# A change to a kernel

A Trainium2 kernel in Tile. Each change is traced through the code before it is run; then its result is given, and at the end why.

## The inputs

From the reference program:

~~~python
D_MODEL = 1024
BATCH = 1
SEQ = 512
DEPTH = 1
CTX_LEN = 256
GRID_W = 64
ROPE_BASE = 10000.0
NORM_EPS = 1e-6
DA_HEADS = 4
DA_QK_DIM = 64
DA_V_DIM = 2 * DA_QK_DIM
DA_WIDTH = DA_HEADS * DA_V_DIM
Q_BLOCK = 128
GLA_HEADS = 4
GLA_K_DIM = 64
GLA_V_DIM = 128
GLA_WIDTH = GLA_HEADS * GLA_V_DIM
GLA_GATE_RANK = 16
GLA_GATE_TAU = 16.0
GLA_CHUNK = 64
MIX_WIDTH = DA_WIDTH + GLA_WIDTH
IN_PROJ_SIZES = (DA_HEADS * 2 * DA_QK_DIM, DA_HEADS * 2 * DA_QK_DIM, DA_WIDTH,
                 GLA_HEADS * GLA_K_DIM, GLA_HEADS * GLA_K_DIM, GLA_WIDTH, GLA_WIDTH,
                 GLA_GATE_RANK, GLA_GATE_RANK)
IN_PROJ_DIM = sum(IN_PROJ_SIZES)
N_GROUPS = 4
EXPERTS_PER_GROUP = 8
N_EXPERTS = N_GROUPS * EXPERTS_PER_GROUP
TOP_K = 2
EXPERT_HIDDEN = 512
DISPATCH_BLOCK = 128
DEPTH_2 = 2
N_BRANCHES = 3
NA_HEADS = 8
NA_HEAD_DIM = 64
NA_WIDTH = NA_HEADS * NA_HEAD_DIM
NA_WIN_H = 8
NA_WIN_W = 16
GM_GROUPS = 4
GM_CHUNK = 128
GM_GROUP_DIM = 128
MLA_HEADS = 8
MLA_Q_RANK = 256
def setup_inputs(seed=0):
    out = dict(first_inputs(seed))
    for name, value in second_inputs(seed + 1).items():
        if name != "x":
            out[name + "_2"] = value
    return out
def setup_inputs(seed=0):
    import zlib
    import numpy as np
    out = dict(_drawn_inputs(seed))
    spreads = {}
    factors = {'norm_mix_g': 7.044,
     'norm_ffn_g': 3.747,
     'da_lambda': 8.0,
     'da_subln_g': 8.0,
     'gla_gate_b': 5.829,
     'gla_norm_g': 8.0,
     'router_group_b': 8.0,
     'router_expert_b': 7.042,
     'final_norm_g': 2.71,
     'ctx_2': 3.259,
     'g_norm1_2': 8.0,
     'g_norm2_2': 4.594,
     'na_q_gain_2': 8.0,
     'na_k_gain_2': 8.0,
     'na_rpb_2': 34.104,
     'gm_ln_g_2': 8.0,
     'gm_ln_b_2': 8.0,
     'gm_b_s_2': 8.0,
     'mla_cq_gain_2': 8.0,
     'mla_ckv_gain_2': 8.0,
     'mla_q_gain_2': 8.0,
     'mla_k_gain_2': 8.0}
    for name, (base, spread) in spreads.items():
        noise = np.random.default_rng([zlib.crc32(name.encode()), seed]).standard_normal(out[name].shape)
        drawn = base * np.exp(spread * noise) if base else spread * noise
        out[name] = jnp.asarray(drawn.astype(out[name].dtype))
    for name, factor in factors.items():
        out[name] = (out[name] * factor).astype(out[name].dtype)
    return out
~~~

## The kernel

This version passes the check below. Parts that the changes do not touch are left out, as marked.

~~~python
import math
from contextlib import ExitStack, contextmanager
import concourse.bass as bass
import concourse.tile as tile
from concourse import mybir
from concourse._compat import with_exitstack
F32 = mybir.dt.float32
F32R = mybir.dt.float32r
I32 = mybir.dt.int32
AF = mybir.ActivationFunctionType
OP = mybir.AluOpType
AX = mybir.AxisListType
P = 128
D = 1024
KD = 8
EPS = 1e-6
NE = 32
CAP = 64
LAMBDA_INIT = 0.8 - 0.6 * math.exp(-0.3 * 0)
class Heap:
    def __init__(self, tc, st, tag, n2, n3, nw):
        self.pool = st.enter_context(tc.tile_pool(name="heap" + tag, bufs=1))
        self.n2, self.n3, self.nw = n2, n3, nw
    def t2(self, name, dt=F32):
        return self.pool.tile([P, 512], dt, name=name, tag="t2", bufs=self.n2)
    def t3(self, name, dt=F32):
        return self.pool.tile([P, 768], dt, name=name, tag="t3", bufs=self.n3)
    def w8(self, name, dt=F32):
        return self.pool.tile([P, 2048], dt, name=name, tag="w8", bufs=self.nw)
    def many(self, count, n, name, dt=F32):
        per = 512 // n
        out = []
        for i in range(0, count, per):
            t = self.t2(f"{name}{i}", dt)
            out += [t[:, j * n:(j + 1) * n] for j in range(min(per, count - i))]
        return out
class Gen:
    def __init__(self, ctx, tc, A, out, parts):
        self.ctx, self.tc, self.nc, self.A, self.out, self.parts = ctx, tc, tc.nc, A, out, parts
        self.cp = ctx.enter_context(tc.tile_pool(name="consts", bufs=1))
        self.sp = ctx.enter_context(tc.tile_pool(name="smalls", bufs=1))
        self.pm = ctx.enter_context(tc.tile_pool(name="psum", bufs=1, space=bass.MemoryType.PSUM))
        self.uid = 0
    def nm(self, s):
        self.uid += 1
        return f"{s}_{self.uid}"
    def mm(self, name="mm"):
        return self.pm.tile([P, 512], F32, name=self.nm(name), tag="mm", bufs=4)
    def dd(self, name="dd"):
        return self.pm.tile([P, 1024], F32, name=self.nm(name), tag="dd", bufs=2)
    def small(self, n, name="s", dt=F32, bufs=6):
        return self.sp.tile([P, n], dt, name=self.nm(name), tag=f"{name}{n}", bufs=bufs)
    def const(self, name, shape=None, dt=F32):
        src = self.A[name]
        t = self.cp.tile(list(src.shape) if shape is None else shape, dt, name=name + "_sb")
        self.nc.sync.dma_start(t, src)
        return t
    def copy_act(self, out, in_, scale=1.0):
        self.nc.scalar.activation(out, in_, AF.Copy, scale=scale)
    def split(self, hi, lo, src):
        self.nc.scalar.activation(hi, src, AF.Copy)
        self.nc.vector.tensor_tensor(lo, src, hi.bitcast(F32), op=OP.subtract)
    def load_split(self, src, name="w"):
        raw = self.H.w8(self.nm(name + "r"))
        self.nc.sync.dma_start(raw, src)
        hi, lo = self.H.w8(self.nm(name + "h"), F32R), self.H.w8(self.nm(name + "l"), F32R)
        self.split(hi, lo, raw)
        return hi, lo
    def mm3(self, out, pairs):
        mm, n = self.nc.tensor.matmul, len(pairs)
        for i, ((ah, al), (bh, bl)) in enumerate(pairs):
            mm(out, ah, bh, start=i == 0, stop=False)
            mm(out, ah, bl, start=False, stop=False)
            mm(out, al, bh, start=False, stop=i == n - 1)
    def rsqrt(self, out, ss, inv_n, tmp):
        nc = self.nc
        v, y, t = tmp
        nc.vector.tensor_scalar(v, ss, inv_n, EPS, op0=OP.mult, op1=OP.add)
        nc.scalar.activation(y, v, AF.Ln)
        nc.scalar.activation(y, y, AF.Exp, scale=-0.5)
        nc.vector.tensor_tensor(t, y, y, op=OP.mult)
        nc.vector.scalar_tensor_tensor(t, t, -0.5, v, op0=OP.mult, op1=OP.mult)
        nc.vector.scalar_tensor_tensor(out, t, 1.5, y, op0=OP.add, op1=OP.mult)
    def rsqrt_s(self, ss, cols, inv_n):
        r = self.small(cols, "rs")
        self.rsqrt(r, ss, inv_n, [self.small(cols, "rst") for _ in range(3)])
        return r
    def sumsq(self, tiles, n):
        nc = self.nc
        ps = self.mm("ss")
        for i, x in enumerate(tiles):
            sq = self.H.t2(self.nm("sq"))[:, :n]
            if i % 2:
                nc.vector.tensor_tensor(sq, x, x, op=OP.mult)
            else:
                nc.scalar.activation(sq, x, AF.Square)
            nc.tensor.matmul(ps[:, :n], self.ones, sq, start=i == 0, stop=i == len(tiles) - 1)
        return ps[:, :n]
    def rms_bcast(self, tiles, n, inv_n):
        ss = self.sumsq(tiles, n)
        r = self.H.t2(self.nm("r"))[:, :n]
        self.rsqrt(r, ss, inv_n, [self.H.t2(self.nm("rt"))[:, :n] for _ in range(3)])
        return r
    def norm_mod(self, xs, a, b, n, name, parts=True):
        nc = self.nc
        r = self.rms_bcast(xs, n, 1.0 / D)
        if parts:
            hi, lo = self.H.many(KD, n, name + "h", F32R), self.H.many(KD, n, name + "l", F32R)
        else:
            full = self.H.many(KD, n, name)
        for k in range(KD):
            t = self.H.t2(self.nm("nt"))[:, :n]
            nc.vector.tensor_tensor(t, xs[k], r, op=OP.mult)
            h = self.H.t2(self.nm("nh"))[:, :n] if parts else full[k]
            nc.scalar.activation(h, t, AF.Identity, bias=b[:, k:k + 1], scale=a[:, k:k + 1])
            if parts:
                self.split(hi[k], lo[k], h)
        return (hi, lo) if parts else full
    def load_x(self, src, n, name):
        xs = self.H.many(KD, n, name)
        for k in range(KD):
            self.nc.sync.dma_start(xs[k], src[k])
        return xs
    def mods(self, cc, w, b, n_groups=3, name="mod"):
# ... lines 125 to 131 left out
        s = self.cp.tile([P, KD, 32], F32, name=name + "s")
# ... lines 133 to 135 left out
        bt = self.cp.tile([P, 48], F32, name=name + "b")
        nc.sync.dma_start(bt, b)
        mod = self.cp.tile([P, 48, 2], F32, name=name)
        for g in range(n_groups):
# ... lines 140 to 149 left out
            for q in range(4):
                nc.tensor.transpose(pt[:, q * P:(q + 1) * P], sb[:, q * P:(q + 1) * P], self.ident)
            nc.vector.tensor_tensor(
                mod[:, g * 16:(g + 1) * 16, :].rearrange("p (j q) c -> p j q c", j=4),
                pt.rearrange("p (q j x) -> p j q x", q=4, j=4)[:, :, :, 0:2],
                bt[:, g * 16:(g + 1) * 16].rearrange("p (j q) -> p j q", j=4)[:, :, :, None].to_broadcast([P, 4, 4, 2]),
                op=OP.add)
        return mod
    def gain1(self, g, mod, sc, c, name):
        t = self.cp.tile([P, KD], F32, name=name)
        self.nc.vector.scalar_tensor_tensor(t, mod[:, sc * 8:sc * 8 + 8, c], 1.0, g, op0=OP.add, op1=OP.mult)
        return t
    def col(self, mod, i, c, name):
        t = self.cp.tile([P, KD], F32, name=name)
        self.nc.vector.tensor_copy(t, mod[:, i * 8:i * 8 + 8, c])
        return t
    def rows(self, ps, h, tok, w, n=256, off=0):
        wk = [(w[0][:, k * 256 + off:k * 256 + off + n], w[1][:, k * 256 + off:k * 256 + off + n]) for k in range(KD)]
        self.mm3(ps, [((tok(h[0][k]), tok(h[1][k])), wk[k]) for k in range(KD)])
    def colsT(self, ps, w, m, h, nk=KD, width=256):
        ws = [tuple(x[:, k * width + m * P:k * width + m * P + P] for x in w) for k in range(nk)]
        self.mm3(ps, [(ws[k], (h[0][k], h[1][k])) for k in range(nk)])
    def tr(self, out, in_):
        k = in_.shape[0]
        self.nc.tensor.transpose(out, in_, self.ident[:k, :k])
    def run(self):
        nc, tc = self.nc, self.tc
        self.ident = self.const("c_ident")
        self.ones = self.cp.tile([P, P], F32, name="ones")
        nc.vector.memset(self.ones, 1.0)
        dram = self.ctx.enter_context(tc.tile_pool(name="dram", bufs=1, space=bass.MemoryType.DRAM))
        self.xs_dram = [dram.tile([KD, P, 512], F32, name=f"xres{i}") for i in range(3)]
        self.ctx_dram = [dict(kna=dram.tile([2, 4, P, 256], F32, name=f"kna{i}"), vna=dram.tile([2, P, 512], F32, name=f"vna{i}"),
                              kml=dram.tile([2, 8, 96, 256], F32, name=f"kml{i}"), vml=dram.tile([2, P, 512], F32, name=f"vml{i}"))
                         for i in range(2)]
        self.v_dram = [dram.tile([512, 512], F32, name=f"vloc{i}") for i in range(2)]
        self.xctx_dram = dram.tile([KD, P, 256], F32, name="xctx")
        self.Xd = dram.tile([NE * CAP, D], F32, name="Xd")
        self.Yd = dram.tile([NE * CAP, D], F32, name="Yd")
        if "1" in self.parts:
            with ExitStack() as st:
                self.cp = st.enter_context(tc.tile_pool(name="consts_a", bufs=1))
                self.H = Heap(tc, st, "a", 52, 8, 6)
                self.front()
                self.moe()
        else:
            self.H = None
            self.xs_dram[0] = self.A["t_x"]
        with ExitStack() as st:
            self.cp = st.enter_context(tc.tile_pool(name="consts_c", bufs=1))
            self.H = Heap(tc, st, "c", 50, 9, 7)
            if "2" in self.parts:
                self.second()
            else:
                xs = self.load_x(self.xs_dram[0], 512, "xo")
                for k in range(KD):
                    nc.sync.dma_start(self.out[k], xs[k])
    def front(self):
        nc, A, H = self.nc, self.A, self.H
        nc = self.nc
        g1 = self.const("norm_mix_g")
        mod = self.mods(A["cc"], A["w_ada"], A["b_ada"], name="mod0")
        self.mod0 = mod
# ... lines 213 to 216 left out
        hc = self.norm_mod(self.load_x(A["ctxT"], 256, "cx"), a_c, b_c, 256, "hc")
        h = self.norm_mod(self.load_x(A["xT"], 512, "xx"), a_l, b_l, 512, "h")
        tok = lambda t: (lambda x: x[:, t * P:(t + 1) * P])
        W = A["w_in"]
        Mf, Mb, Msf, Msb = (self.const(n) for n in ("c_Mf", "c_Mb", "c_Msf", "c_Msb"))
        mkf, mkb = self.const("c_mkf", dt=I32), self.const("c_mkb", dt=I32)
        gg, sg = self.const("gla_norm_g"), self.const("da_subln_g")
        nc.vector.tensor_scalar(sg, sg, 1.0 - LAMBDA_INIT, None, op0=OP.mult)
        GK = H.many(6, 256, "gk")
        GV = [H.t2(f"gv{i}") for i in range(6)]
        src = [(h, t) for t in range(4)] + [(hc, t) for t in range(2)]
        w = self.load_split(W[0])
        for i, (hh, t) in enumerate(src):
            ps = self.mm()
            self.rows(ps[:, :256], hh, tok(t), w)
            self.copy_act(GK[i], ps[:, :256])
        for c in range(2):
            w = self.load_split(W[1 + c])
            for i, (hh, t) in enumerate(src):
                ps = self.mm()
                self.rows(ps[:, :256], hh, tok(t), w)
                nc.vector.tensor_copy(GV[i][:, c * 256:(c + 1) * 256], ps[:, :256])
        wl = self.cp.tile([P, KD * 32], F32, name="wlr")
        nc.sync.dma_start(wl, A["w_lr"])
        wlh, wll = self.cp.tile([P, KD * 32], F32R, name="wlrh"), self.cp.tile([P, KD * 32], F32R, name="wlrl")
        self.split(wlh, wll, wl)
        w2 = self.const("gla_w2")
        G = [H.t2(f"g{i}") for i in range(6)]
        for hh, n, base in ((h, 512, 0), (hc, 256, 4)):
# ... lines 246 to 269 left out
        S = {0: None, 1: None}
# ... lines 271 to 293 left out
        def decay(d, i):
            ps = self.mm("el")
            M = (Mf, Mb)[d]
            for t in range(2):
                nc.tensor.matmul(ps[:, t * 2:t * 2 + 2], G[i][:, d * 256 + t * P:d * 256 + (t + 1) * P], M[:, 128:130], start=True, stop=True)
            e = self.small(4, "el", bufs=16)
            nc.scalar.activation(e, ps[:, :4], AF.Exp)
            El[d, i] = e.rearrange("p (t c) -> p t c", c=2)[:, :, 0]
            return e
# ... lines 303 to 320 left out
        for i in range(4):
            po = self.dd("go")
            qd, sc = [], []
            for d in range(2):
                ps = self.mm("gb")
                M = (Mf, Mb)[d]
# ... lines 327 to 384 left out
        nlam = self.cp.tile([P, 1], F32, name="nlam")
        nc.vector.tensor_tensor(nlam, le[:, 1:2], le[:, 0:1], op=OP.subtract)
        nc.vector.tensor_scalar(nlam, nlam, -LAMBDA_INIT, None, op0=OP.add)
        V = [H.t2(f"dv{i}") for i in range(6)]
# ... lines 389 to 394 left out
        for hd in range(4):
# ... lines 396 to 414 left out
            for t in range(4):
                Pm, sums = [], []
                for m in range(2):
                    sl = slice(m * 64, m * 64 + 64)
                    s = self.dd("S")
                    for j in range(2):
                        q = (qh[sl, t * P:(t + 1) * P], ql[sl, t * P:(t + 1) * P])
                        self.mm3(s[:, j * 512:j * 512 + 384], [(q, (kh[sl, j * 384:(j + 1) * 384], kl[sl, j * 384:(j + 1) * 384]))])
                    p, sm = self.softmax(s.rearrange("p (j x) -> p j x", j=2)[:, :, :384], 768)
                    Pm.append(p)
                    sums.append(sm)
                r = self.small(2, "dr")
                nc.vector.reciprocal(r[:, 0:1], sums[0])
                nc.vector.reciprocal(r[:, 1:2], sums[1])
                nc.vector.tensor_tensor(r[:, 1:2], r[:, 1:2], nlam, op=OP.mult)
                nc.gpsimd.tensor_scalar(Pm[1], Pm[1], r[:, 1:2], None, op0=OP.mult)
                nc.vector.scalar_tensor_tensor(Pm[0], Pm[0], r[:, 0:1], Pm[1], op0=OP.mult, op1=OP.add)
                pt = self.transpose_p(Pm[0], 6)
                for kt in range(6):
                    nc.tensor.matmul(po[:, t * P:(t + 1) * P], V[kt][:, hd * P:(hd + 1) * P], pt[:, kt * P:(kt + 1) * P],
                                     start=kt == 0, stop=kt == 5)
            o = mix[hd] = H.t2(self.nm("mix"))
            self.copy_act(o, po)
            r = self.rms_bcast([o], 512, 1.0 / 128)
            nc.vector.scalar_tensor_tensor(o, o, sg[:, 0:1], r, op0=OP.mult, op1=OP.mult)
        mh, ml = H.many(8, 512, "mxh", F32R), H.many(8, 512, "mxl", F32R)
        for k in range(8):
            self.split(mh[k], ml[k], mix[k])
        X = self.load_x(A["xT"], 512, "xr")
        for c in range(4):
            w = self.load_split(A["w_out"][c])
            for m in range(2):
                ps = self.mm()
                self.colsT(ps, w, m, (mh, ml))
                i = 2 * c + m
                nc.vector.scalar_tensor_tensor(X[i], ps, self.gt1[:, i:i + 1], X[i], op0=OP.mult, op1=OP.add)
        self.X = X
    def silu(self, out, ps):
        nc = self.nc
        e = self.H.t2(self.nm("se"))
        nc.scalar.activation(e, ps, AF.Exp, scale=-1.0)
        nc.vector.tensor_scalar(e, e, 1.0, None, op0=OP.add)
        nc.vector.reciprocal(e, e)
        nc.vector.tensor_tensor(out, ps, e, op=OP.mult)
    def softmax(self, s, n):
        nc = self.nc
        m = self.small(1, "mx", bufs=24)
        nc.vector.tensor_reduce(m, s, axis=AX.XY if len(s.shape) == 3 else AX.X, op=OP.max, negate=True)
        p = (self.H.t3 if n > 512 else self.H.t2)(self.nm("p"))[:, :n]
        sm = self.small(1, "sm", bufs=24)
        po = p.rearrange("p (j x) -> p j x", j=s.shape[1]) if len(s.shape) == 3 else p
        nc.scalar.activation(po, s, AF.Exp, bias=m, accum_out=sm)
        return p, sm
    def transpose_p(self, p, nt):
# ... lines 469 to 471 left out
        for i, a in enumerate(range(0, nt, half)):
            ps = self.mm("tp")
            for j in range(half):
                self.tr(ps[:, j * P:(j + 1) * P], p[:, (a + j) * P:(a + j + 1) * P])
            if i % 2 == 0:
                self.copy_act(pt[:, a * P:(a + half) * P], ps[:, :half * P])
            else:
                nc.vector.tensor_copy(pt[:, a * P:(a + half) * P], ps[:, :half * P])
        return pt
    def moe(self):
        nc, A, H, tc = self.nc, self.A, self.H, self.tc
        g2 = self.const("norm_ffn_g")
        a2, b2 = self.gain1(g2, self.mod0, 4, 0, "a2l"), self.col(self.mod0, 3, 0, "b2l")
        X = self.X
        zt = H.w8("zeros")
        nc.gpsimd.memset(zt, 0.0)
        zeros = []
        for i in range(8):
            zeros.append(nc.gpsimd.dma_start(self.Xd[i * 256:(i + 1) * 256, :].rearrange("(p r) d -> p (r d)", p=P), zt))
        h2 = self.norm_mod(X, a2, b2, 512, "h2", parts=False)
        wr = self.const("w_router")
        br = self.const("b_router", [P, 36])
        lg = self.cp.tile([P, 4, 36], F32, name="lg")
        ps = self.mm("lg")
        for t in range(4):
            for k in range(KD):
                nc.tensor.matmul(ps[:, t * 36:(t + 1) * 36], h2[k][:, t * P:(t + 1) * P], wr[:, k, :], start=k == 0, stop=k == KD - 1)
        nc.vector.tensor_tensor(lg, ps[:, :144].rearrange("p (t c) -> p t c", t=4), br[:, None, :].to_broadcast([P, 4, 36]), op=OP.add)
        rows = [H.w8(self.nm("h2r")) for _ in range(2)]
        for t in range(4):
            for q in range(2):
                ps = self.mm("h2t")
                for j in range(4):
                    self.tr(ps[:, j * P:(j + 1) * P], h2[q * 4 + j][:, t * P:(t + 1) * P])
                o = (t % 2) * 1024 + q * 512
                if q:
                    nc.vector.tensor_copy(rows[t // 2][:, o:o + 512], ps)
                else:
                    self.copy_act(rows[t // 2][:, o:o + 512], ps)
        io8 = self.const("c_rev8")
        io4 = self.const("c_rev4")
        io32 = self.const("c_io32")
        tri = self.const("c_tri")
        ct = lambda shape, name: self.cp.tile([P] + shape, F32, name=name)
        tt, ts = nc.vector.tensor_tensor, nc.vector.tensor_scalar
        b3 = lambda ap, n: ap[:, :, None].to_broadcast([P, 4, n])
        def argmax(val, n, rev, name):
            mx, ix, oh = ct([4], name + "m"), ct([4], name + "i"), ct([4, n], name + "o")
            nc.vector.tensor_reduce(mx, val, axis=AX.X, op=OP.max)
            tt(oh, val, b3(mx, n), op=OP.is_ge)
            tt(oh, oh, rev[:, None, :].to_broadcast([P, 4, n]), op=OP.mult)
            nc.vector.tensor_reduce(ix, oh, axis=AX.X, op=OP.max)
            tt(oh, rev[:, None, :].to_broadcast([P, 4, n]), b3(ix, n), op=OP.is_equal)
            ts(ix, ix, -1.0, float(n), op0=OP.mult, op1=OP.add)
            return mx, ix, oh
        gm, gi, go = argmax(lg[:, :, 0:4], 4, io4, "ga")
        gx = ct([4, 4], "gx")
        tt(gx, lg[:, :, 0:4], b3(gm, 4), op=OP.subtract)
        nc.scalar.activation(gx, gx, AF.Exp)
        gw = ct([4], "gw")
        nc.vector.tensor_reduce(gw, gx, axis=AX.X, op=OP.add)
        nc.vector.reciprocal(gw, gw)
        eg, et = ct([4, 8], "eg"), ct([4, 8], "et")
        for g in range(4):
            o = eg if g == 0 else et
            tt(o, lg[:, :, 4 + 8 * g:12 + 8 * g], go[:, :, g:g + 1].to_broadcast([P, 4, 8]), op=OP.mult)
            if g:
                tt(eg, eg, et, op=OP.add)
        m1, i1, o1 = argmax(eg, 8, io8, "e1")
        e2 = ct([4, 8], "e2")
        nc.vector.scalar_tensor_tensor(e2, o1, -3.0e38, eg, op0=OP.mult, op1=OP.add)
        m2, i2, _ = argmax(e2, 8, io8, "e2")
        wt = ct([2, 4], "wt")
        tt(wt[:, 1], m2, m1, op=OP.subtract)
        nc.scalar.activation(wt[:, 1], wt[:, 1], AF.Exp)
        ts(wt[:, 0], wt[:, 1], 1.0, None, op0=OP.add)
        nc.vector.reciprocal(wt[:, 0], wt[:, 0])
        tt(wt[:, 0], wt[:, 0], gw, op=OP.mult)
        tt(wt[:, 1], wt[:, 1], wt[:, 0], op=OP.mult)
        eid = ct([2, 4], "eid")
        for j, i in enumerate((i1, i2)):
            nc.vector.scalar_tensor_tensor(eid[:, j], gi, 8.0, i, op0=OP.mult, op1=OP.add)
        oh = ct([2, 4, 32], "oh")
        for j in range(2):
            tt(oh[:, j], io32[:, None, :].to_broadcast([P, 4, 32]), b3(eid[:, j], 32), op=OP.is_equal)
        ob = ct([4, 32], "ob")
        tt(ob, oh[:, 0], oh[:, 1], op=OP.add)
        ps = self.mm("rk")
        for t in range(4):
            for u in range(t + 1):
                nc.tensor.matmul(ps[:, t * 32:(t + 1) * 32], tri if u == t else self.ones, ob[:, u, :], start=u == 0, stop=u == t)
        rank = ct([2, 4], "rank")
        for j in range(2):
            tt(oh[:, j], oh[:, j], ps[:, :128].rearrange("p (t e) -> p t e", t=4), op=OP.mult)
        nc.vector.tensor_reduce(rank, oh, axis=AX.X, op=OP.add)
        slot = ct([2, 4], "slot")
        nc.vector.scalar_tensor_tensor(slot, eid, float(CAP), rank, op0=OP.mult, op1=OP.add)
        idx = [[self.cp.tile([P, 1], I32, name=f"idx{j}{t}") for t in range(4)] for j in range(2)]
        for j in range(2):
            for t in range(4):
                nc.vector.tensor_copy(idx[j][t], slot[:, j, t:t + 1])
        sc = []
        for t in range(4):
            for j in range(2):
                s = nc.gpsimd.indirect_dma_start(
                    out=self.Xd[:, :], out_offset=bass.IndirectOffsetOnAxis(ap=idx[j][t][:, :1], axis=0),
                    in_=rows[t // 2][:, (t % 2) * 1024:(t % 2 + 1) * 1024], in_offset=None)
                for o in sc:
                    tc.declare_no_dep(s.ins, o.ins, reason="distinct rows")
                sc.append(s)
        x4 = lambda name: H.w8(self.nm(name))
        ys = []
        for pr in range(NE // 2):
            wg = [[None] * 2, [None] * 2]
            wu = [[None] * 2, [None] * 2]
            wd = [[None] * 2, [None] * 2]
            xb = H.w8(self.nm("xb"))
            nc.gpsimd.dma_start(xb[:, :1024], self.Xd[pr * P:(pr + 1) * P, :])
            xT = xb[:, 1024:]
            for q in range(2):
                ps = self.mm("xt")
                for j in range(4):
                    self.tr(ps[:, j * P:(j + 1) * P], xb[:, (q * 4 + j) * P:(q * 4 + j + 1) * P])
                if q:
                    nc.vector.tensor_copy(xT[:, q * 512:(q + 1) * 512], ps)
                else:
                    self.copy_act(xT[:, q * 512:(q + 1) * 512], ps)
            acc = []
            for nm, src in (("wg", A["expert_w_gate"]), ("wu", A["expert_w_up"])):
                ps = self.mm(nm)
                for half in range(2):
                    w = []
                    for e in range(2):
                        t = H.w8(self.nm(nm))
                        nc.sync.dma_start(t, src[2 * pr + e, half])
                        w.append(t)
                    for kk in range(4):
                        k = half * 4 + kk
                        for e in range(2):
                            nc.tensor.matmul(ps[64 * e:64 * e + 64, :], xT[:, k * P + 64 * e:k * P + 64 * e + 64],
                                             w[e][:, kk * 512:(kk + 1) * 512], start=k == 0, stop=k == KD - 1)
                acc.append(ps)
            hr = H.t2(self.nm("hr"))
            self.silu(hr, acc[0])
            nc.vector.tensor_tensor(hr, hr, acc[1], op=OP.mult)
            ps = self.mm("ht")
            for j in range(4):
                self.tr(ps[:, j * P:(j + 1) * P], hr[:, j * P:(j + 1) * P])
            hT = H.t2(self.nm("hT"))
            self.copy_act(hT, ps)
            py = [self.mm("py") for _ in range(2)]
            for half in range(2):
                w = []
                for e in range(2):
                    t = H.w8(self.nm("wd"))
                    nc.sync.dma_start(t, A["expert_w_down"][2 * pr + e, half])
                    w.append(t)
                for ff in range(2):
                    f = half * 2 + ff
                    for c in range(2):
                        for e in range(2):
                            nc.tensor.matmul(py[c][64 * e:64 * e + 64, :], hT[:, f * P + 64 * e:f * P + 64 * e + 64],
                                             w[e][:, ff * 1024 + c * 512:ff * 1024 + (c + 1) * 512], start=f == 0, stop=f == 3)
            yb = H.w8(self.nm("yb"))
            self.copy_act(yb[:, :512], py[0])
            nc.vector.tensor_copy(yb[:, 512:1024], py[1])
            ys.append(nc.gpsimd.dma_start(self.Yd[pr * P:(pr + 1) * P, :], yb[:, :1024]))
        yr = []
        for t in range(4):
            ab = H.w8(self.nm("ab"))
            for j in range(2):
                nc.gpsimd.indirect_dma_start(
                    out=ab[:, j * 1024:(j + 1) * 1024], out_offset=None, in_=self.Yd[:, :],
                    in_offset=bass.IndirectOffsetOnAxis(ap=idx[j][t][:, :1], axis=0))
            nc.scalar.activation(ab[:, 1024:], ab[:, 1024:], AF.Copy, scale=wt[:, 1, t:t + 1])
            nc.vector.scalar_tensor_tensor(ab[:, :1024], ab[:, :1024], wt[:, 0, t:t + 1], ab[:, 1024:], op0=OP.mult, op1=OP.add)
            yr.append(ab)
        for m in range(KD):
            ps = self.mm("yT")
            for t in range(4):
                self.tr(ps[:, t * P:(t + 1) * P], yr[t][:, m * P:(m + 1) * P])
            nc.vector.scalar_tensor_tensor(X[m], ps, self.gt2[:, m:m + 1], X[m], op0=OP.mult, op1=OP.add)
        gf = self.const("final_norm_g")
        r = self.rms_bcast(X, 512, 1.0 / D)
        for m in range(KD):
            nc.vector.scalar_tensor_tensor(X[m], X[m], gf[:, m:m + 1], r, op0=OP.mult, op1=OP.mult)
            nc.gpsimd.dma_start(self.xs_dram[0][m], X[m])
    def second(self):
        nc, A = self.nc, self.A
        self.rope_c, self.rope_s = self.const("c_rc"), self.const("c_rs")
        mods, gn1, gn2 = [], [], []
        for L in range(2):
            gn1.append(self.const(f"g_norm1_{L}"))
            gn2.append(self.const(f"g_norm2_{L}"))
            mods.append(self.mods(A["cc2"], A["w_mod"][L], A["b_mod"][L], name=f"mod2{L}"))
        for L in range(2):
            mod = mods[L]
            for c, n in ((1, 256), (0, 512)):
                last = L == 1
                kv_only = last and c == 1
                pre = f"{L}{c}"
                m = dict(a1=self.gain1(gn1[L], mod, 1, c, "a1" + pre), b1=self.col(mod, 0, c, "b1" + pre))
                if not kv_only:
                    m.update(g1=self.col(mod, 2, c, "g1" + pre), a2=self.gain1(gn2[L], mod, 4, c, "a2" + pre),
                             b2=self.col(mod, 3, c, "b2" + pre), g2=self.col(mod, 5, c, "g2" + pre))
                if c:
                    src = A["ctx2T"] if L == 0 else self.xctx_dram
                    dst = self.xctx_dram if L == 0 else None
                else:
                    src = self.xs_dram[L]
                    dst = self.out if last else self.xs_dram[1]
                self.path(L, n, m, src, dst, kv_only)
    def path(self, L, n, m, src, dst, kv_only):
        nc, A, H = self.nc, self.A, self.H
        T = n // P
        lat = n == 512
        W = A["w_in2"][L]
        sfx = f"_{L}"
        xs = self.load_x(src, n, "x2")
        h = self.norm_mod(xs, m["a1"], m["b1"], n, "h")
        del xs
        tok = lambda t: (lambda x: x[:, t * P:(t + 1) * P])
        nkeys = 768 if lat else 256
        kh = [H.t3(self.nm("nkh"), F32R) for _ in range(4)] if lat else H.many(4, 256, "nkh", F32R)
        kl = [H.t3(self.nm("nkl"), F32R) for _ in range(4)] if lat else H.many(4, 256, "nkl", F32R)
        self.qk_rows(h, T, W, 0, A["na_k_gain"][L], 1.0, [t[:, :n] for t in kh], [t[:, :n] for t in kl], "k")
        V = [H.t2(self.nm("nv")) for _ in range(T)]
# ... lines 699 to 768 left out
        gkv = self.cp.tile([P, 1], F32, name=self.nm("gkv"))
# ... lines 770 to 790 left out
        ps = self.mm()
# ... lines 792 to 796 left out
        if not kv_only:
            gcq = self.cp.tile([P, 2], F32, name=self.nm("gcq"))
# ... lines 799 to 810 left out
        gk96 = self.cp.tile([P, 96], F32, name=self.nm("gk96"))
        nc.sync.dma_start(gk96, A["mla_k_gain"][L])
        gq96 = self.cp.tile([P, 96], F32, name=self.nm("gq96"))
        nc.sync.dma_start(gq96, A["mla_q_gain"][L])
        kc = [self.cp.tile([P, 1], F32, name=self.nm("kc")) for _ in range(2)]
# ... lines 816 to 818 left out
        for half in range(2):
            wkv = self.load_split_part(A["mla_w_ukv"][L, half], 512)
            KR, VR = [H.t2(self.nm("mkr")) for _ in range(T)], H.many(T, 256, "mvr")
# ... lines 822 to 829 left out
            KR = [x[:, :384] for x in KR]
# ... lines 831 to 839 left out
            if not kv_only:
                wq = self.load_split_part(A["mla_w_uq"][L, half], 768)
                QR = [H.t2(self.nm("mqr")) for _ in range(T)]
# ... lines 843 to 906 left out
        ws = H.t2(self.nm("ws"))
# ... lines 908 to 944 left out
        acc = H.many(8, n, "acc")
# ... lines 946 to 970 left out
        X = self.load_x(src, n, "xr")
# ... lines 972 to 997 left out
        for k in range(KD):
            nc.gpsimd.dma_start(dst[k], X[k])
    def load_split_part(self, src, n):
        raw = self.H.w8(self.nm("pr"))[:, :n]
        self.nc.sync.dma_start(raw, src)
        hi, lo = self.H.w8(self.nm("ph"), F32R)[:, :n], self.H.w8(self.nm("pl"), F32R)[:, :n]
        self.split(hi, lo, raw)
        return hi, lo
    def split_gain(self, hi, lo, ps, g):
        self.nc.scalar.activation(hi, ps, AF.Copy, scale=g)
        self.nc.vector.scalar_tensor_tensor(lo, ps, g, hi.bitcast(F32), op0=OP.mult, op1=OP.subtract)
    def normalize(self, p, sm):
        r = self.small(1, "rn", bufs=24)
        self.nc.vector.reciprocal(r, sm)
        self.nc.vector.tensor_scalar(p, p, r, None, op0=OP.mult)
    def qk_rows(self, h, T, W, c0, gain, mul, hi, lo, name, blocks=False):
        nc, H = self.nc, self.H
        g = self.cp.tile([P, 1], F32, name=self.nm("g" + name))
# ... lines 1016 to 1046 left out
        nc, H = self.nc, self.H
# ... lines 1048 to 1053 left out
        tt = nc.vector.tensor_tensor
# ... lines 1055 to 1073 left out
@with_exitstack
def kernel_body(ctx: ExitStack, tc: tile.TileContext, A, out, parts="12"):
    Gen(ctx, tc, A, out, parts).run()
def layout(inp):
    import numpy as np
    f = np.float32
    A = {}
    ca = np.ascontiguousarray
    x = {k: np.asarray(v) for k, v in inp.items()}
    def tiles(v):
        return ca(v.reshape(-1, P).T)
    def chunks(w, cols):
        k, n = w.shape
        return ca(w.reshape(k // P, P, n // cols, cols).transpose(2, 1, 0, 3).reshape(n // cols, P, -1))
    def xT(v):
        return ca(v.T.reshape(KD, P, -1))
    def modw(w):
        return ca(w.reshape(KD, P, 3, 2048).transpose(2, 0, 1, 3))
# ... lines 1092 to 1096 left out
        A[n] = tiles(x[n][0])
# ... lines 1098 to 1114 left out
        A[n] = ca(x[n][0].reshape(NE, 2, 4, P, 512).transpose(0, 1, 3, 2, 4).reshape(NE, 2, P, 2048))
# ... lines 1116 to 1120 left out
    ws = []
# ... lines 1122 to 1127 left out
    for n in ("na_q_gain", "na_k_gain"):
        A[n] = ca(np.tile(x[n + "_2"], (1, 2))[:, :, None])
# ... lines 1130 to 1142 left out
        A[n] = np.stack([chunks(x[n + "_2"][i], 512) for i in range(2)])
# ... lines 1144 to 1149 left out
    for n in ("mla_q", "mla_k"):
        gn = x[n + "_gain_2"]
        A[n + "_gain"] = ca(np.broadcast_to(gn[:, None], (2, P, 96)))
        col = np.ones((2, P, 1), f)
        col[:, :64, 0] = gn[:, :64]
        A[n + "_gcol"] = col
# ... lines 1156 to 1160 left out
    A["ffn_w2"] = np.stack([np.stack([chunks(x["ffn_w2_2"][i][q * 1024:(q + 1) * 1024], 256) for q in range(4)]) for i in range(2)])
    A["c_ident"] = np.eye(P, dtype=f)
    i, j = np.arange(P)[None, :], np.arange(P)[:, None]
    one16 = f(1.0 / 16)
    mf = ((j <= i) * 1.0 - (j <= 63)) / 16
# ... lines 1166 to 1169 left out
    A["c_mkf"], A["c_mkb"] = (j <= i).astype(np.int32), (j >= i).astype(np.int32)
    tk = np.arange(512)
    pos = np.stack([tk // 64, tk % 64], -1).astype(f)
    def table(nf):
        inv = np.power(f(10000.0), -np.arange(nf, dtype=f) / f(nf)).astype(f)
        ang = (pos[:, :, None] * inv).astype(f)
        return np.cos(ang).astype(f), np.sin(ang).astype(f)
    cs, sn = table(16)
    dd = np.arange(64)
    ax, fr = dd // 32, dd % 16
    cosT, sinT = cs[:, ax, fr].T, sn[:, ax, fr].T
    cosT, sinT = np.tile(cosT, (2, 1)), np.tile(sinT, (2, 1))
    A["c_cosk"], A["c_sink"], A["c_cosq"], A["c_sinq"] = ca(cosT), ca(sinT), ca(cosT * f(0.125)), ca(sinT * f(0.125))
    rot = np.zeros((P, P), f)
    for m in range(P):
        if m % 32 < 16:
            rot[m + 16, m] = -1
        else:
            rot[m - 16, m] = 1
    A["c_rot"] = rot
    cs, sn = table(8)
    A["c_rc"], A["c_rs"] = (ca(v.reshape(4, P, 16).transpose(1, 0, 2)) for v in (cs, sn))
    rep = lambda v: ca(np.broadcast_to(np.asarray(v, f)[None], (P, len(v))))
    A["c_rev8"], A["c_rev4"], A["c_io32"] = rep(8 - np.arange(8)), rep(4 - np.arange(4)), rep(np.arange(32))
    A["c_tri"] = (j < i).astype(f)
    return A
def kernel(**inputs):
    import numpy as _np
    import concourse.bacc as _bacc
    import concourse.tile as _tile
    from concourse.bass_utils import run_bass_kernel_spmd as _run
    nc = _bacc.Bacc("TRN2", target_bir_lowering=False, num_devices=1)
    arrays, args = {}, {}
    for name, a in layout(inputs).items():
        arrays[f"in_{name}_dram"] = a
        args[name] = nc.dram_tensor(f"in_{name}_dram", a.shape, mybir.dt.from_np(a.dtype), kind="ExternalInput").ap()
    out = nc.dram_tensor("out_0_dram", (KD, P, 512), F32, kind="ExternalOutput").ap()
    with _tile.TileContext(nc) as tc:
        kernel_body(tc, args, out)
    r = _run(nc, [arrays], core_ids=[0])
    got = r.results[0]["out_0_dram"]
    return _np.ascontiguousarray(got.reshape(D, 512).T)[None]
~~~

## The check

Each version is built for the chip and then run in the instruction-level simulator with its race detector on. The run must end, and the outputs must be finite and agree with the reference within bounds. A version can fail by a data race, a semaphore race, a deadlock, NaN or inf, wrong values, a read of memory that it has not written, or a refusal by the build. The simulator fills memory that was never written with NaN and refuses most reads of bytes that still belong to an earlier tile. Tile gives a tile its slot at its first write; tiles of one tag take their slots in the order in which the code first writes them, while other ready work may be reordered; a deadlock over slots is found when the kernel is built.

## Change 1, to the kernel above

~~~diff
--- before.py
+++ after.py
@@ -16,6 +16,8 @@
 EPS = 1e-6
 NE = 32
 CAP = 64
+OVF = -(-(1024 - CAP) // CAP)
+MAXB = -(-(512 - CAP) // CAP)
 LAMBDA_INIT = 0.8 - 0.6 * math.exp(-0.3 * 0)
 class Heap:
     def __init__(self, tc, st, tag, n2, n3, nw):
@@ -185,7 +187,8 @@
         self.v_dram = [dram.tile([512, 512], F32, name=f"vloc{i}") for i in range(2)]
         self.xctx_dram = dram.tile([KD, P, 256], F32, name="xctx")
         self.Xd = dram.tile([NE * CAP, D], F32, name="Xd")
-        self.Yd = dram.tile([NE * CAP, D], F32, name="Yd")
+        self.Xo = dram.tile([OVF * CAP, D], F32, name="Xo")
+        self.Yd = dram.tile([(NE + OVF) * CAP, D], F32, name="Yd")
         if "1" in self.parts:
             with ExitStack() as st:
                 self.cp = st.enter_context(tc.tile_pool(name="consts_a", bufs=1))
@@ -449,9 +452,9 @@
                 i = 2 * c + m
                 nc.vector.scalar_tensor_tensor(X[i], ps, self.gt1[:, i:i + 1], X[i], op0=OP.mult, op1=OP.add)
         self.X = X
-    def silu(self, out, ps):
+    def silu(self, out, ps, rows=P):
         nc = self.nc
-        e = self.H.t2(self.nm("se"))
+        e = self.H.t2(self.nm("se"))[:rows]
         nc.scalar.activation(e, ps, AF.Exp, scale=-1.0)
         nc.vector.tensor_scalar(e, e, 1.0, None, op0=OP.add)
         nc.vector.reciprocal(e, e)
@@ -485,9 +488,10 @@
         X = self.X
         zt = H.w8("zeros")
         nc.gpsimd.memset(zt, 0.0)
-        zeros = []
-        for i in range(8):
-            zeros.append(nc.gpsimd.dma_start(self.Xd[i * 256:(i + 1) * 256, :].rearrange("(p r) d -> p (r d)", p=P), zt))
+        for i in range(NE * CAP // 256):
+            nc.gpsimd.dma_start(self.Xd[i * 256:(i + 1) * 256, :].rearrange("(p r) d -> p (r d)", p=P), zt)
+        for i in range(0, OVF * CAP, 192):
+            nc.gpsimd.dma_start(self.Yd[NE * CAP + i:NE * CAP + i + 192, :].rearrange("(p r) d -> p (r d)", p=96), zt[:96])
         h2 = self.norm_mod(X, a2, b2, 512, "h2", parts=False)
         wr = self.const("w_router")
         br = self.const("b_router", [P, 36])
@@ -560,31 +564,58 @@
         for t in range(4):
             for u in range(t + 1):
                 nc.tensor.matmul(ps[:, t * 32:(t + 1) * 32], tri if u == t else self.ones, ob[:, u, :], start=u == 0, stop=u == t)
-        rank = ct([2, 4], "rank")
+        cnt, end, nb = ct([32], "cnt"), ct([32], "end"), ct([32], "nb")
+        for t in range(4):
+            nc.tensor.matmul(ps[:, 128:160], self.ones, ob[:, t, :], start=t == 0, stop=t == 3)
+        nc.vector.tensor_copy(cnt, ps[:, 128:160])
+        rank, base, sl, over = ct([2, 4], "rank"), ct([2, 4], "base"), ct([2, 4], "sl"), ct([2, 4], "over")
+        ts(nb, cnt, float(CAP), None, op0=OP.is_gt)
+        for j in range(2, MAXB + 1):
+            nc.vector.scalar_tensor_tensor(nb, cnt, float(CAP * j), nb, op0=OP.is_gt, op1=OP.add)
+        nc.vector.tensor_copy(end, nb)
+        for sh in (1, 2, 4, 8, 16):
+            nx = ct([32], f"end{sh}")
+            nc.vector.tensor_copy(nx[:, :sh], end[:, :sh])
+            tt(nx[:, sh:], end[:, sh:], end[:, :32 - sh], op=OP.add)
+            end = nx
+        n_over = self.cp.tile([P, 1], I32, name="n_over")
+        nc.vector.tensor_copy(n_over, end[:, 31:32])
+        beg = ct([32], "beg")
+        tt(beg, end, nb, op=OP.subtract)
+        ohb = ct([2, 4, 32], "ohb")
         for j in range(2):
+            tt(ohb[:, j], oh[:, j], beg[:, None, :].to_broadcast([P, 4, 32]), op=OP.mult)
             tt(oh[:, j], oh[:, j], ps[:, :128].rearrange("p (t e) -> p t e", t=4), op=OP.mult)
         nc.vector.tensor_reduce(rank, oh, axis=AX.X, op=OP.add)
-        slot = ct([2, 4], "slot")
-        nc.vector.scalar_tensor_tensor(slot, eid, float(CAP), rank, op0=OP.mult, op1=OP.add)
+        nc.vector.tensor_reduce(base, ohb, axis=AX.X, op=OP.add)
+        ts(over, rank, float(CAP), None, op0=OP.is_ge)
+        nc.vector.scalar_tensor_tensor(sl, eid, float(CAP), rank, op0=OP.mult, op1=OP.add)
+        nc.vector.scalar_tensor_tensor(base, base, float(CAP), rank, op0=OP.mult, op1=OP.add)
+        ts(base, base, float((NE - 1) * CAP), None, op0=OP.add)
+        tt(base, base, sl, op=OP.subtract)
+        tt(base, base, over, op=OP.mult)
+        tt(sl, sl, base, op=OP.add)
         idx = [[self.cp.tile([P, 1], I32, name=f"idx{j}{t}") for t in range(4)] for j in range(2)]
         for j in range(2):
             for t in range(4):
-                nc.vector.tensor_copy(idx[j][t], slot[:, j, t:t + 1])
-        sc = []
-        for t in range(4):
-            for j in range(2):
-                s = nc.gpsimd.indirect_dma_start(
-                    out=self.Xd[:, :], out_offset=bass.IndirectOffsetOnAxis(ap=idx[j][t][:, :1], axis=0),
-                    in_=rows[t // 2][:, (t % 2) * 1024:(t % 2 + 1) * 1024], in_offset=None)
-                for o in sc:
-                    tc.declare_no_dep(s.ins, o.ins, reason="distinct rows")
-                sc.append(s)
-        x4 = lambda name: H.w8(self.nm(name))
-        ys = []
+                nc.vector.tensor_copy(idx[j][t], sl[:, j, t:t + 1])
+        def scatter(dst, index, last):
+            sc = []
+            for t in range(4):
+                for j in range(2):
+                    s = nc.gpsimd.indirect_dma_start(
+                        out=dst[:, :], out_offset=bass.IndirectOffsetOnAxis(ap=index[j][t][:, :1], axis=0),
+                        in_=rows[t // 2][:, (t % 2) * 1024:(t % 2 + 1) * 1024], in_offset=None, bounds_check=last, oob_is_err=False)
+                    for o in sc:
+                        tc.declare_no_dep(s.ins, o.ins, reason="distinct rows")
+                    sc.append(s)
+        scatter(self.Xd, idx, NE * CAP - 1)
+        nov = nc.values_load(n_over[0:1, 0:1], min_val=0, max_val=OVF)
+        cur = self.cp.tile([P, 1], F32, name="cur")
+        pcol = self.const("c_pcol")
+        with tc.If(nov > 0):
+            self.further_blocks(nov, sl, end, cur, pcol, scatter)
         for pr in range(NE // 2):
-            wg = [[None] * 2, [None] * 2]
-            wu = [[None] * 2, [None] * 2]
-            wd = [[None] * 2, [None] * 2]
             xb = H.w8(self.nm("xb"))
             nc.gpsimd.dma_start(xb[:, :1024], self.Xd[pr * P:(pr + 1) * P, :])
             xT = xb[:, 1024:]
@@ -635,7 +666,7 @@
             yb = H.w8(self.nm("yb"))
             self.copy_act(yb[:, :512], py[0])
             nc.vector.tensor_copy(yb[:, 512:1024], py[1])
-            ys.append(nc.gpsimd.dma_start(self.Yd[pr * P:(pr + 1) * P, :], yb[:, :1024]))
+            nc.gpsimd.dma_start(self.Yd[pr * P:(pr + 1) * P, :], yb[:, :1024])
         yr = []
         for t in range(4):
             ab = H.w8(self.nm("ab"))
@@ -656,6 +687,80 @@
         for m in range(KD):
             nc.vector.scalar_tensor_tensor(X[m], X[m], gf[:, m:m + 1], r, op0=OP.mult, op1=OP.mult)
             nc.gpsimd.dma_start(self.xs_dram[0][m], X[m])
+    def further_blocks(self, nov, sl, end, cur, pcol, scatter):
+        nc, A, H, tc = self.nc, self.A, self.H, self.tc
+        ts = nc.vector.tensor_scalar
+        z = H.w8("zo")
+        nc.gpsimd.memset(z, 0.0)
+        for i in range(0, OVF * CAP, 192):
+            nc.gpsimd.dma_start(self.Xo[i:i + 192, :].rearrange("(p r) d -> p (r d)", p=96), z[:96])
+        far = self.cp.tile([P, 2, 4], F32, name="far")
+        ts(far, sl, float(NE * CAP), 4096.0, op0=OP.is_lt, op1=OP.mult)
+        nc.vector.scalar_tensor_tensor(far, sl, -float(NE * CAP), far, op0=OP.add, op1=OP.add)
+        ido = [[self.cp.tile([P, 1], I32, name=f"ido{j}{t}") for t in range(4)] for j in range(2)]
+        for j in range(2):
+            for t in range(4):
+                ts(far[:, j, t:t + 1], far[:, j, t:t + 1], 0.0, None, op0=OP.max)
+                nc.vector.tensor_copy(ido[j][t], far[:, j, t:t + 1])
+        scatter(self.Xo, ido, OVF * CAP - 1)
+        nc.vector.memset(cur, 0.0)
+        with tc.For_i(0, nov, 1):
+            f = self.cp.tile([P, 36], F32, name="ovf")
+            iw = [self.cp.tile([P, 1], I32, name=f"ovw{h}") for h in range(2)]
+            ix, iy = self.cp.tile([P, 1], I32, name="ovx"), self.cp.tile([P, 1], I32, name="ovy")
+            ts(f[:, :32], end, cur[:, 0:1], None, op0=OP.is_le)
+            nc.vector.tensor_reduce(f[:, 32:33], f[:, :32], axis=AX.X, op=OP.add)
+            for h in range(2):
+                ts(f[:, 33:34], f[:, 32:33], 2.0 * P, float(h * P), op0=OP.mult, op1=OP.add)
+                nc.vector.tensor_tensor(iw[h], f[:, 33:34], pcol, op=OP.add)
+            nc.vector.scalar_tensor_tensor(f[:, 34:35], cur, float(CAP), pcol, op0=OP.mult, op1=OP.add)
+            nc.vector.tensor_copy(ix, f[:, 34:35])
+            ts(f[:, 35:36], f[:, 34:35], float(NE * CAP), None, op0=OP.add)
+            nc.vector.tensor_copy(iy, f[:, 35:36])
+            ts(cur, cur, 1.0, None, op0=OP.add)
+            def fetch(out, src, index, n=P):
+                nc.gpsimd.indirect_dma_start(out=out, out_offset=None, in_=src,
+                                             in_offset=bass.IndirectOffsetOnAxis(ap=index[:n, :1], axis=0))
+            xb = H.w8(self.nm("oxb"))
+            fetch(xb[:CAP, :1024], self.Xo[:, :], ix, CAP)
+            xT = xb[:, 1024:]
+            ps = self.mm("oxt")
+            for k in range(KD):
+                self.tr(ps[:, k * CAP:(k + 1) * CAP], xb[:CAP, k * P:(k + 1) * P])
+            self.copy_act(xT[:, :512], ps)
+            acc = []
+            for nm in ("gate", "up"):
+                ps = self.mm("oa")
+                for h in range(2):
+                    w = H.w8(self.nm("ow"))
+                    fetch(w, A["expert_w_" + nm].rearrange("e h p f -> (e h p) f"), iw[h])
+                    for kk in range(4):
+                        k = 4 * h + kk
+                        nc.tensor.matmul(ps[:CAP], xT[:, k * CAP:(k + 1) * CAP], w[:, kk * 512:(kk + 1) * 512],
+                                         start=k == 0, stop=k == KD - 1)
+                acc.append(ps)
+            hr = H.t2(self.nm("ohr"))
+            self.silu(hr[:CAP], acc[0][:CAP], rows=CAP)
+            nc.vector.tensor_tensor(hr[:CAP], hr[:CAP], acc[1][:CAP], op=OP.mult)
+            ps = self.mm("oht")
+            for j in range(4):
+                self.tr(ps[:, j * CAP:(j + 1) * CAP], hr[:CAP, j * P:(j + 1) * P])
+            hT = H.t2(self.nm("ohT"))
+            self.copy_act(hT[:, :256], ps[:, :256])
+            py = [self.mm("opy") for _ in range(2)]
+            for h in range(2):
+                w = H.w8(self.nm("ow"))
+                fetch(w, A["expert_w_down"].rearrange("e h p f -> (e h p) f"), iw[h])
+                for ff in range(2):
+                    k = 2 * h + ff
+                    for c in range(2):
+                        nc.tensor.matmul(py[c][:CAP], hT[:, k * CAP:(k + 1) * CAP], w[:, ff * 1024 + c * 512:ff * 1024 + (c + 1) * 512],
+                                         start=k == 0, stop=k == 3)
+            yb = H.w8(self.nm("oyb"))
+            for c in range(2):
+                nc.vector.tensor_copy(yb[:CAP, c * 512:(c + 1) * 512], py[c][:CAP])
+            nc.gpsimd.indirect_dma_start(out=self.Yd[:, :], out_offset=bass.IndirectOffsetOnAxis(ap=iy[:CAP, :1], axis=0),
+                                         in_=yb[:CAP, :1024], in_offset=None)
     def second(self):
         nc, A = self.nc, self.A
         self.rope_c, self.rope_s = self.const("c_rc"), self.const("c_rs")
@@ -1191,6 +1296,7 @@
     A["c_rc"], A["c_rs"] = (ca(v.reshape(4, P, 16).transpose(1, 0, 2)) for v in (cs, sn))
     rep = lambda v: ca(np.broadcast_to(np.asarray(v, f)[None], (P, len(v))))
     A["c_rev8"], A["c_rev4"], A["c_io32"] = rep(8 - np.arange(8)), rep(4 - np.arange(4)), rep(np.arange(32))
+    A["c_pcol"] = np.arange(P, dtype=f)[:, None].copy()
     A["c_tri"] = (j < i).astype(f)
     return A
 def kernel(**inputs):
~~~

### Trace

1. The diff, hunk by hunk.
- Constants: `OVF` = ceil(960/64) = 15, `MAXB` = ceil(448/64) = 7.
- DRAM: new `Xo` [960, 1024]; `Yd` grows from 2048 to 3008 rows.
- `silu` gains `rows`, slicing its `t2` tile.
- Zero fill: `Xd` as before, plus `Yd` rows from 2048 on, out of `zt[:96]`.
- Routing: a new matmul group in `ps[:, 128:160]` of tile "rk"; new `cp` tiles `cnt`, `end*`, `nb`, `beg`, `ohb`, `base`, `sl`, `over`, `n_over`, `cur`, `pcol`; `scatter` with `bounds_check`; `values_load`; `tc.If`.
- The unused lists `wg`, `wu`, `wd`, `ys` are removed; the DMAs stay.
- `further_blocks`: zeroes `Xo`, scatters into it, then a `For_i` using tags `w8`, `t2`, `mm`.
- `layout` adds `c_pcol` [128, 1].

2. Removed code. `zeros`, `ys`, `x4` were Python names that no printed line reads. Every DMA is still issued and Tile derives its waits from the accesses, so no wait goes with them.

3. Zero fill. `range(0, 960, 192)` gives 0, 192, 384, 576, 768. For `Yd` the first trip covers rows 2048–2239 and the last 2816–3007, the final row. With `p=96`, r = 2, so each side is [96, 2048], matching `zt[:96]`. The same five trips cover `Xo` rows 0–959. The `Yd` fill sits outside the `If`, so all 3008 rows are written before the final gather even when the branch is skipped.

4. Does the count group damage the ranks in bank "rk"? The Trainium skill, PSUM — Partial Sum Buffer, states that a first matmul clears the written-bits of the whole bank but not the data, and warns that an open group would then overwrite. The four rank groups (columns 0–127) end at `stop=u == t` before the group at 128–159 starts in the code. TensorE matmuls complete in program order. No later matmul adds into 0–127, so the ranks survive. Both readers, `tensor_copy(cnt, ...)` and the `tt(oh...)`, are VectorE with one PSUM input each.

5. Block counts. `nb` = sum over j = 1..7 of [cnt > 64j]. cnt 64 gives 0, 65 gives 1, 128 gives 1, 129 gives 2, 512 gives 7. A token picks two different experts, so cnt ≤ 512. Can the total pass `max_val=OVF`? An expert with b blocks holds at least 64b + 1 picks, so a total of 16 needs more than 1024 picks. The total is at most 15.

6. Prefix sum. Each shift writes a fresh tile `end1` … `end16`: columns [:sh] by copy, [sh:] by add, so all 32 columns are written and no operand overlaps its output. After sh = 16, `end` is the inclusive sum and `beg = end - nb` the exclusive one. The names are distinct, so no tag with one slot is shared.

7. Slots. `ohb[:, j]` reads `oh[:, j]` on the line before `oh` is multiplied by the ranks, so it sees the one-hot. For rank < 64, `over` = 0 and `sl` = 64·eid + rank, equal to the old `slot`. For rank ≥ 64, `sl` = 64·beg + rank + 1984. With beg = 0 and rank = 64 this is 2048; with beg = 14 and rank = 127 it is 3007, inside `Yd`.

8. Scatters. Into `Xd`, `bounds_check` = 2047 with `oob_is_err=False` drops overflow rows. For `Xo`, `far` = sl − 2048 + 4096·[sl < 2048]: ordinary rows give 2048 to 4095, above 959 and dropped; overflow rows give 0 to 959. The Trainium skill, DMA: Bandwidth & Descriptors, requires unique scatter indices; (expert, rank) pairs are unique and `beg` keeps experts apart, which also justifies `declare_no_dep`. That call links only scatters within one `sc` list, so the dependence on the zero fill stays.

9. Loop indices. `cur` is written by `memset(cur, 0.0)` before the loop; `pcol` is loaded by `const` before the `If`. Take nb[3] = 2 and nb[10] = 1: `end` is 0 for experts 0–2, 2 for 3–9, 3 from 10 on. cur = 0 counts 3, cur = 1 counts 3, cur = 2 counts 10, the right experts. `iw[h]` = 256e + 128h + p ≤ 8191, the row in `(e h p)`. `ix[:64]` = 64·cur + p ≤ 959 and `iy[:64]` ≤ 3007. The increment of `cur` follows its readers as a tracked write after read.

10. Loop data. `fetch` writes `xb[:64, :1024]` and the transposes read only that part, with `ident[:64, :64]`, giving [128, 64] each; eight fill 512 columns, all copied to `xT[:, :512]`. Matmuls are K = 128, M = 64, N = 512, one bank. `silu` and the product read only `[:CAP]`. Four transposes write 256 columns and `hT[:, :256]` copies just those. The down weights use `ff * 1024 + c * 512` as the main loop does, with k = 2h + ff. `py[0]` and `py[1]` are separate tiles, so their groups lie in separate banks. Only `yb[:64, :1024]` is written and scattered. GpSimd touches no PSUM.

11. Can the slots deadlock? Tag `w8` has 6. The two `rows` tiles are read inside the `If`, so take them as held throughout; take `z` as held too, leaving 3. The loop needs `xb` plus one `w`; `xb` frees after the last up matmul, before `yb`. Tag `mm` has 4: "rk" is finished before `idx`; in the loop `oxt` frees after its copy, both `oa` free once `hr` is formed, and `oht` plus two `opy` make 3. Tag `t2` has 52, with `X` holding 8 and the loop adding 3. No cycle forms.

12. Space. The new `cp` tiles come to about 3 KiB a partition. Several constants of `consts_a` lie in lines left out, so the total cannot be formed.

13. Is the branch taken? The earlier version passes with `slot` = 64·eid + rank, where a rank of 64 or more would collide with the next expert's rows. That points to nov = 0 on these inputs, with the `If` skipped and steps 3 to 8 giving the old result. Steps 9 to 11 cover the other case.

14. Operand forms. New to this kernel are `values_load`, a `For_i` nested in an `If`, and a `tensor_tensor` with an int32 output. The Trainium skill, VectorE: DVE Perf Modes, gives fp32 arithmetic exact for integers below 2^24, and 8191 fits. On the nesting the Trainium skill does not say.

15. Weighing. No printed line leads to a failure. The riskiest new access is the gather from the enlarged `Yd`, closed by the unconditional fill `for i in range(0, OVF * CAP, 192)` and by the bound of 3007 on `sl`. What remains is a possible refusal by the build over space or control flow, which the printed code does not establish. The version is expected to pass.

Verdict before the run: it passes the check (chance of passing: 64 in 100).

### Result

The version deadlocked.

~~~text
DeadlockException: Deadlock detected!
Tile oxb_643_4185 (needed by I-4157, BassTileLoopBlock from kernel.py::707) is waiting for a slot of tag 'w8' of pool 'heapa' (bufs=6); only 2 of that tag's slots are held (by h2r_632_3859, h2r_633_3860), but this control-flow block can't start until as many are free as its body uses.
If the tiles on a line above must be live at the same time, raise bufs= for their tag or give some of them another tag.
  line 1313, in kernel: with _tile.TileContext(nc) as tc:
~~~

## Trying a fix

Step 11 of the trace weighed `w8` and missed this. It counted tiles live together; the message says the loop block starts only when as many slots are free as its body uses. `h2r_632` and `h2r_633`, the two `rows` tiles, hold 2 of 6 and leave 4. The body makes eight tiles: `oxb`, six `ow` (two each for gate, up and down) and `oyb`. Cycling, these can take all six slots. `rows` was allocated outside the `If` and read by its scatters, and the message shows both tiles still held at the loop, so waiting cannot help. The `For_i` added by the change set it off. With `w8` left at 6 slots and the two `rows` tiles held, a repair has to bring the body to four slots or fewer, and to three if `zo` counts beside them in the `If`. Reusing tiles inside the body does this without more SBUF, whose total is not printed. Tag `mm` has six tiles over four slots, but no holder outside the branch; `t2` needs three of 52.

~~~diff
--- before.py
+++ after.py
@@ -724,4 +724,5 @@
             xb = H.w8(self.nm("oxb"))
             fetch(xb[:CAP, :1024], self.Xo[:, :], ix, CAP)
+            ws = [H.w8(self.nm("ow")) for _ in range(2)]
             xT = xb[:, 1024:]
             ps = self.mm("oxt")
@@ -733,5 +734,5 @@
                 ps = self.mm("oa")
                 for h in range(2):
-                    w = H.w8(self.nm("ow"))
+                    w = ws[h]
                     fetch(w, A["expert_w_" + nm].rearrange("e h p f -> (e h p) f"), iw[h])
                     for kk in range(4):
@@ -750,5 +751,5 @@
             py = [self.mm("opy") for _ in range(2)]
             for h in range(2):
-                w = H.w8(self.nm("ow"))
+                w = ws[h]
                 fetch(w, A["expert_w_down"].rearrange("e h p f -> (e h p) f"), iw[h])
                 for ff in range(2):
@@ -757,5 +758,5 @@
                         nc.tensor.matmul(py[c][:CAP], hT[:, k * CAP:(k + 1) * CAP], w[:, ff * 1024 + c * 512:ff * 1024 + (c + 1) * 512],
                                          start=k == 0, stop=k == 3)
-            yb = H.w8(self.nm("oyb"))
+            yb = xb
             for c in range(2):
                 nc.vector.tensor_copy(yb[:CAP, c * 512:(c + 1) * 512], py[c][:CAP])
~~~

The body now makes three `w8` tiles, `oxb` and two `ow`, against four free slots; `zo` would make exactly four. Each refill of `ws[h]` waits for the matmuls that read it, and `yb = xb` overwrites columns 0 to 1023 only after the transposes have read them; `xT` lies above. No SBUF is added. What remains is a fault hidden by the deadlock: the `mm` slots, which the body may need in full, the space total, or the nested control flow. Chance of passing: 69 in 100.

The patched version passed the check.

The run confirms that three `w8` tiles in the body clear the build, with `w8` left at 6 slots (the patched version was not run on a chip). It does not show whether `zo` counts, or whether `yb = xb` was needed. The patch cures the fault. Within a trip, a weight fetch into `ws[h]` waits for the matmuls that read its last contents. By step 13 the branch is probably not taken on these inputs, so the run likely did not execute the loop body; that the reuse of `ws` and `xb` keeps its values right rests on the reading of the code. The six `mm` tiles were accepted on four slots.

## Why change 1 failed

The deciding rule comes from the message: a control-flow block starts only when as many slots of a tag as its body uses (or bufs, where bufs is smaller) are free or already held by tiles that the body uses. A slot held by a tile from outside the block, and kept until after it, is lost to the whole loop. The main expert loop over `pr` is a Python `for`, unrolled before and after the change, and each tile takes its slot at its first write, so its 14 `w8` tiles per trip can share 6 slots.

On a chip. The build stops while the instructions are being ordered, so no program exists and nothing reaches a chip.

The trace in hindsight. Step 11 went wrong: "The loop needs `xb` plus one `w`; `xb` frees after the last up matmul, before `yb`." It counted the peak of live tiles, as in unrolled code, and assumed without checking that slots are granted one by one inside `tc.For_i`. The `H.w8` calls under `with tc.For_i(0, nov, 1):` had to be set against the 3 slots that the step itself left free.

"No cycle forms" is therefore false, and the `mm` and `t2` counts rested on the same unchecked model, though neither tag failed: the patched version keeps its 6 `mm` tiles on 4 slots, likely because none is held at entry.

Step 14 noted the nesting as new but did not link it to slots. Step 13 was no shelter, since a skipped branch is still built. Step 15's "No printed line leads to a failure" falls with step 11. The index arithmetic of steps 3 and 5 to 9 recounts correctly.

To carry over. When a change adds a `tc.For_i` or `tc.If` whose body uses tiles of a shared tag, count every tile of that tag used in the body, not the peak live at once, and compare that count, or bufs where bufs is smaller (the patched version's 6 `mm` tiles on 4 slots were accepted), with bufs minus the slots held across the block's entry by tiles that the body does not use. This applies even if the branch is never taken at run time.
